# A change to a kernel

A Trainium2 kernel in Tile. Each change is traced through the code before it is run; then its result is given, and at the end why.

## The inputs

From the reference program:

~~~python
D_MODEL = 1024
BATCH = 1
SEQ = 256
DEPTH = 2
CHUNK = 64
Q_BLOCK = 128
N_GROUPS = 4
GROUP_WIDTH = D_MODEL // N_GROUPS
D_MIX = N_GROUPS * GROUP_WIDTH
HEAD_DIM = 64
N_HEADS_G = GROUP_WIDTH // HEAD_DIM
DIFF_D = HEAD_DIM // 2
Q_LORA = 256
KV_LORA = 128
QK_NOPE = 64
QK_ROPE = 32
V_HEAD = HEAD_DIM
ROPE_THETA = 10000.0
IDX_HEADS = 8
IDX_DIM = 32
TOPK_MAX = 256
BAND_CHUNKS = 8
REL_CLIP = 128
D_FF = 2816
N_EXPERTS = 8
TOP_K = 2
D_FF_EXPERT = 3584
N_DENSE = (DEPTH + 1) // 2
N_MOE = DEPTH // 2
EPS = 1e-6
IN_LAYOUT = (
    ('a_q', N_HEADS_G * 2 * DIFF_D), ('a_k', N_HEADS_G * 2 * DIFF_D), ('a_v', N_HEADS_G * 2 * DIFF_D),
    ('b_qd', Q_LORA), ('b_kvd', KV_LORA), ('b_kr', QK_ROPE),
    ('c_q', GROUP_WIDTH), ('c_k', GROUP_WIDTH), ('c_v', GROUP_WIDTH),
    ('c_qi', IDX_HEADS * IDX_DIM), ('c_ki', IDX_DIM), ('c_wi', IDX_HEADS),
    ('d_q', GROUP_WIDTH), ('d_k', GROUP_WIDTH), ('d_v', GROUP_WIDTH),
)
_drawn_inputs = setup_inputs
def setup_inputs(seed: int = 0) -> dict:
    key = jax.random.key(seed)
    ks = jax.random.split(key, 24)
    h = N_HEADS_G
    def nrm(k, shape, fan_in, s=1.0):
        return jax.random.normal(k, shape, jnp.float32) * (s * fan_in ** -0.5)
    def gain(k, shape):
        return 1.0 + 0.1 * jax.random.normal(k, shape, jnp.float32)
    return {
        'x': jax.random.normal(ks[0], (BATCH, SEQ, D_MODEL), jnp.float32),
        'c': jax.random.normal(ks[1], (BATCH, D_MODEL), jnp.float32),
        'ada_w': nrm(ks[2], (DEPTH, D_MODEL, 6 * D_MODEL), D_MODEL, 0.5),
        'ada_b': 0.02 * jax.random.normal(ks[3], (DEPTH, 6 * D_MODEL), jnp.float32),
        'mix_norm_g': gain(ks[4], (DEPTH, D_MODEL)),
        'ffn_norm_g': gain(ks[5], (DEPTH, D_MODEL)),
        'w_in': nrm(ks[6], (DEPTH, D_MODEL, D_IN), D_MODEL),
        'w_out': nrm(ks[7], (DEPTH, D_MIX, D_MODEL), D_MIX),
        'diff_lambda': 0.1 * jax.random.normal(ks[8], (DEPTH, 4, DIFF_D), jnp.float32),
        'diff_norm_g': gain(ks[9], (DEPTH, 2 * DIFF_D)),
        'mla_q_norm_g': gain(ks[10], (DEPTH, Q_LORA)),
        'mla_kv_norm_g': gain(ks[11], (DEPTH, KV_LORA)),
        'mla_w_uq': nrm(ks[12], (DEPTH, Q_LORA, h * (QK_NOPE + QK_ROPE)), Q_LORA),
        'mla_w_ukv': nrm(ks[13], (DEPTH, KV_LORA, h * (QK_NOPE + V_HEAD)), KV_LORA),
        'band_rel_bias': 0.2 * jax.random.normal(ks[14], (DEPTH, h, 2 * REL_CLIP + 1), jnp.float32),
        'ffn_w1': nrm(ks[15], (N_DENSE, D_MODEL, D_FF), D_MODEL),
        'ffn_w3': nrm(ks[16], (N_DENSE, D_MODEL, D_FF), D_MODEL),
        'ffn_w2': nrm(ks[17], (N_DENSE, D_FF, D_MODEL), D_FF),
        'moe_router': nrm(ks[18], (N_MOE, D_MODEL, N_EXPERTS), D_MODEL),
        'moe_w1': nrm(ks[19], (N_MOE, N_EXPERTS, D_MODEL, D_FF_EXPERT), D_MODEL),
        'moe_w3': nrm(ks[20], (N_MOE, N_EXPERTS, D_MODEL, D_FF_EXPERT), D_MODEL),
        'moe_w2': nrm(ks[21], (N_MOE, N_EXPERTS, D_FF_EXPERT, D_MODEL), D_FF_EXPERT),
        'final_norm_g': gain(ks[22], (D_MODEL,)),
    }
def setup_inputs(seed=0):
    import zlib
    import numpy as np
    out = dict(_drawn_inputs(seed))
    spreads = {}
    factors = {'diff_lambda': 3.77, 'mla_q_norm_g': 8.0, 'mla_kv_norm_g': 3.902, 'band_rel_bias': 3.832}
    for name, (base, spread) in spreads.items():
        noise = np.random.default_rng([zlib.crc32(name.encode()), seed]).standard_normal(out[name].shape)
        drawn = base * np.exp(spread * noise) if base else spread * noise
        out[name] = __import__('jax').numpy.asarray(drawn.astype(out[name].dtype))
    for name, factor in factors.items():
        out[name] = (out[name] * factor).astype(out[name].dtype)
    return out
~~~

## The kernel

This version passes the check below. Parts that the changes do not touch are left out, as marked.

~~~python
import math
from contextlib import ExitStack
import numpy as np
import concourse.bass as bass
import concourse.tile as tile
from concourse import mybir
from concourse._compat import with_exitstack
F32 = mybir.dt.float32
F32R = mybir.dt.float32r
BF = mybir.dt.bfloat16
I32 = mybir.dt.int32
U32 = mybir.dt.uint32
AF = mybir.ActivationFunctionType
ALU = mybir.AluOpType
AX = mybir.AxisListType
PSUM = bass.MemoryType.PSUM
P = 128
T = 256
D = 1024
KC = 8
# ... lines 21 to 23 left out
NE = 8
# ... lines 25 to 27 left out
S_C, S_MG, S_FG, S_AB, S_QG, S_KG, S_DG, N_S = 0, 8, 24, 40, 136, 140, 142, 144
C_TRI, C_IOTA, C_ALIBI, C_MASK, C_ROPE, N_C = 0, 128, 256, 1280, 1536, 1792
@with_exitstack
def trunk(ctx, tc, I, out):
    nc = tc.nc
    pe, act, dve, pool = nc.tensor, nc.scalar, nc.vector, nc.gpsimd
    const = ctx.enter_context(tc.tile_pool(name="const", bufs=1))
    ring = ctx.enter_context(tc.tile_pool(name="ring", bufs=NRAW))
    half = ctx.enter_context(tc.tile_pool(name="half", bufs=NHALF))
    main = ctx.enter_context(tc.tile_pool(name="main", bufs=1))
    ps = ctx.enter_context(tc.tile_pool(name="ps", bufs=1, space=PSUM))
    def bank(tag):
        return ps.tile([P, 512], F32, name=tag, tag=tag, bufs={"pj": 4, "sc": 2, "tp": 2}[tag])
    act.preload_act_table_set("natural_log_exp_and_others")
    def load(src, a, b):
        raw = ring.tile([P, 2048], F32, name="raw")
        v = raw[:, :a * b].rearrange("p (a b) -> p a b", a=a)
        nc.sync.dma_start(v, src)
        return v
    class Split:
        def __init__(self, v, a, b):
            self.per = max(1, 1024 // b)
            self.parts = []
            for k in range(0, a, self.per):
                n = min(self.per, a - k)
                hi = half.tile([P, 1024], F32R, name="hi")[:, :n * b].rearrange("p (a b) -> p a b", a=n)
                lo = half.tile([P, 1024], F32R, name="lo")[:, :n * b].rearrange("p (a b) -> p a b", a=n)
                act.copy(hi, v[:, k:k + n])
                dve.tensor_sub(lo, v[:, k:k + n], hi.bitcast(F32))
                self.parts.append((hi, lo))
        def __call__(self, k, c0, c1):
            hi, lo = self.parts[k // self.per]
            return hi[:, k % self.per, c0:c1], lo[:, k % self.per, c0:c1]
    def load_split(src, a, b):
        return Split(load(src, a, b), a, b)
    def rows(w, r0, nk, c0, c1):
        return w[r0:r0 + nk * P, c0:c1].rearrange("(k p) n -> p k n", p=P)
    class Acc:
        def __init__(self, tag):
            self.t = bank(tag)
            self.first = True
        def mm(self, o, lhsT, rhs, stop=False):
            pe.matmul(o, lhsT, rhs, start=self.first, stop=stop, skip_group_check=True)
            self.first = False
        def mm3(self, o, s, m, stop=False):
            self.mm(o, s[0], m[0])
            self.mm(o, s[0], m[1])
            self.mm(o, s[1], m[0], stop)
    def put_split(hi, lo, src):
        act.copy(hi, src)
        dve.tensor_sub(lo, src, hi.bitcast(F32))
    sm = const.tile([P, N_S], F32)
    nc.sync.dma_start(sm, I["small"])
    ident = const.tile([P, P], F32)
    nc.sync.dma_start(ident, I["ident"])
    x_raw = load(I["x"].rearrange("b (t p) d -> p (b t) d", p=P), 2, D)
    cz = const.tile([P, KC, 64], F32)
    dve.memset(cz, 0.0)
    sg = const.tile([P, KC], F32)
    act.activation(sg, sm[:, S_C:S_C + 8], AF.Exp, scale=-1.0)
    dve.tensor_scalar_add(sg, sg, 1.0)
    dve.reciprocal(sg, sg)
    dve.tensor_mul(cz[:, :, 32], sm[:, S_C:S_C + 8], sg)
    epst = const.tile([P, 1], F32)
# ... lines 92 to 97 stand in the diff
    class Ada:
        def __init__(self, l, m0, m1):
            self.l, self.m0, self.m1 = l, m0, m1
            self.todo = [(m, kh) for m in range(m0, m1) for kh in range(2)]
            self.acc = None
        def step(self):
            l, m0, m1 = self.l, self.m0, self.m1
            first = self.acc is None
            if first:
                self.acc = bank("pj")
            m, kh = self.todo.pop(0)
            w = load(rows(I["ada_w"][l], kh * 512, 4, m * 512, m * 512 + 512), 4, 512)
            for r in range(4):
                pe.matmul(self.acc[32 * r:32 * r + 32, :], cz[:, kh * 4 + r, 32 - (m - m0):64 - (m - m0)],
                          w[:, r, :], start=first, stop=not self.todo, skip_group_check=True,
                          tile_position=(0, 32 * r))
# ... lines 114 to 116 left out
            e = main.tile([P, 512], F32, name="rs")
# ... lines 118 to 133 left out
    def mod(l, i):
        return mods[l].rearrange("p m j -> p (m j)")[:, 8 * i:8 * i + 8]
    xT = const.tile([P, KC, T], F32)
    for t in range(2):
        for g in range(2):
            b = bank("tp").rearrange("p (k f) -> p k f", k=4)
            for k in range(4):
                pe.transpose(b[:, k], x_raw[:, t, (4 * g + k) * P:(4 * g + k + 1) * P], ident)
            dve.tensor_copy(xT[:, 4 * g:4 * g + 4, t * P:(t + 1) * P], b)
    def rsqrt_bcast(o, ms, n, f=1.0):
        u = main.tile([P, 2 * T], F32, name="rs")
        y, w = u[:, :n], u[:, T:T + n]
# ... lines 146 to 171 stand in the diff
            t = main.tile([P, T], F32, name="hn_t", bufs=2) if dst is None else dst[:, k]
            dve.tensor_mul(t, xT[:, k], rstd)
            yield t
    def modulate(l, gcol, ish, isc, ts, keep=None):
        A = main.tile([P, 8], F32, name="modA", bufs=2)
        dve.scalar_tensor_tensor(A, mod(l, isc), 1.0, sm[:, gcol:gcol + 8], op0=ALU.add, op1=ALU.mult)
        B = mod(l, ish)
        hi = main.tile([P, KC, T], F32R, name="hnh") if keep is None else None
# ... lines 180 to 193 stand in the diff
    xn = list(scaled(st.rstd(), xn))
    first = Ada(0, 0, 4)
    while first.todo:
        first.step()
    C = {}
    def constants_in():
        cst = load(I["cst"].rearrange("p (a n) -> p a n", a=1), 1, N_C)[:, 0]
        alibi = const.tile([P, 4, T], BF)
        dve.tensor_copy(alibi.rearrange("p h s -> p (h s)"), cst[:, C_ALIBI:C_ALIBI + 1024])
        mask = const.tile([P, T], F32)
        dve.tensor_copy(mask, cst[:, C_MASK:C_MASK + T])
        rope = const.tile([P, T], F32)
# ... lines 206 to 208 left out
        iota = const.tile([P, P], F32)
# ... lines 210 to 213 left out
    def mixer(l, wk, ts):
# ... lines 215 to 240 left out
        oTh = main.tile([P, KC, T], F32R, name="oTh")
        oTl = main.tile([P, KC, T], F32R, name="oTl")
        def attend(g, qk, ncomp, bias, v, rowed=False, extra=None, coef=None, post=None):
            for qt in range(2):
                n = P * (qt + 1)
                off = P if qt == 0 else 0
                sums = wk.tile([P, 8], F32, name="sums", bufs=2)
                probs = [None] * ncomp
# ... lines 249 to 252 left out
                for banks in turns:
                    accs = []
                    for js in banks:
                        acc = Acc("sc")
# ... lines 257 to 260 left out
                    for i in range(len(banks[0])):
                        for (acc, s), js in zip(accs, banks):
                            qk(acc, s[:, i], qt, js[i], n)
                    for (acc, s), js in zip(accs, banks):
# ... lines 265 to 267 left out
                        for i, j in enumerate(js):
                            dve.tensor_tensor_reduce(pr[:, i], s[:, i], bias(qt, j, off, n), scale=-1.0, scalar=-LOWEST,
                                                     op0=ALU.add, op1=ALU.min, accum_out=nm[:, i:i + 1])
                        for i, j in enumerate(js):
                            act.activation(pr[:, i], pr[:, i], AF.Exp, scale=-1.0, bias=nm[:, i:i + 1],
                                           accum_out=sums[:, j:j + 1])
                            probs[j] = pr[:, i]
# ... lines 275 to 289 stand in the diff
                    for h in range(4):
                        pe.transpose(b[:, h], probs[h][:, sb * P:sb * P + P], ident)
# ... lines 292 to 317 stand in the diff
                acc.mm(o, q[r:r + 64, h // 2, qt * P:qt * P + P], k[r:r + 64, h // 2, :n], True)
            return f
        def pair(c0, names, scale=1.0):
            aq, ak = Acc("pj"), Acc("pj")
            project(c0, c0 + 512, 4, [(aq, half2(aq)[:, 0], "fm", 0), (aq, half2(aq)[:, 1], "fm", 128),
                                      (ak, half2(ak)[:, 0], "fm", 256), (ak, half2(ak)[:, 1], "fm", 384)])
            k = wk.tile([P, 2, T], F32, name=names[1])
# ... lines 325 to 328 left out
            act.activation(q, half2(aq), AF.Copy, scale=scale)
# ... lines 330 to 338 left out
        def masked(qt, j, off, n):
# ... lines 340 to 358 left out
        dg = wk.tile([P, 1], F32, name="dg")
        dve.tensor_scalar_mul(dg, sm[:, S_DG + l:S_DG + l + 1], 1.0 - lam_init)
        sk = Acc("pj")
        raw = ring.tile([P, 2048], F32, name="raw")[:, :KC * 72].rearrange("p (k n) -> p k n", k=KC)
        nc.sync.dma_start(raw[:, :, :40], rows(w_in, 0, KC, 2208, 2248))
        nc.sync.dma_start(raw[:, :, 40:], rows(w_in, 0, KC, 1152, 1184))
        for k0 in range(0, KC, 4):
            w2_ = []
            for n in ("hi", "lo"):
                w2_.append(half.tile([P, 1024], F32R, name=n)[:, :512].rearrange("p (k n) -> p k n", k=4))
# ... lines 369 to 387 left out
        def indexer():
            for qt in range(2):
# ... lines 390 to 403 left out
                for i in range(8):
                    m8 = wk.tile([P, 8], F32, name="m8", bufs=2)
# ... lines 406 to 410 left out
        def group_c():
            cq, ck = pair(1184, ("cq", "ck"), 0.125)
            def slopes(acc, s, qt, js, off, n):
                acc.mm(s, ident_b, alibi[:, js.start:4:js.step, off:off + n])
            return lambda: attend(2, qk64(cq, ck), 4, lambda qt, j, off, n: sel[qt], cv, rowed=True, extra=slopes)
        def group_d():
            dq, dk = pair(2248, ("dq", "dk"), 0.125)
            adv = Acc("pj")
            project(2760, 3016, 8, [(adv, half2(adv)[:, 0], "tm0", 0), (adv, half2(adv)[:, 1], "tm1", 0)])
            vd = v_out("vd", adv)
            return lambda: attend(3, qk64(dq, dk), 4, lambda qt, j, off, n: rel[:, j, off:off + n], vd, rowed=True)
        def group_b():
            va, aqd = mixed(512, "va")
            qd = wk.tile([P, 2, T], F32, name="qd")
            act.copy(qd, half2(aqd))
            ab = Acc("pj")
            project(1024, 1152, 8, [(ab, half2(ab)[:, 0], "fm", 0)])
            kvd = wk.tile([P, 1, T], F32, name="kvd")
            act.copy(kvd, half2(ab)[:, 0:1])
            qnh = wk.tile([P, 2, T], F32R, name="qnh")
            qnl = wk.tile([P, 2, T], F32R, name="qnl")
            kvh = wk.tile([P, 1, T], F32R, name="kvh")
            kvl = wk.tile([P, 1, T], F32R, name="kvl")
# ... lines 434 to 440 stand in the diff
                for k in range(nk):
# ... lines 442 to 447 stand in the diff
            for k in range(2):
                w4 = wq_raw[:, k].rearrange("p (h n) -> p h n", h=4)
                for (o0, o1), (s0, s1) in (((0, 96), (0, 96)), ((96, 112), (80, 96)), ((112, 128), (64, 80))):
                    put_split(uqh[:, k, :, o0:o1], uql[:, k, :, o0:o1], w4[:, :, s0:s1])
            ukv = load_split(I["mla_w_ukv"][l].rearrange("(k p) n -> p k n", p=P), 1, 512)
            qb = wk.tile([96, 4, T], F32, name="qb")
            kb = wk.tile([96, 4, T], F32, name="kb")
            def turn(dst, src, nh):
                t1, t2 = (wk.tile([P, 512], F32, name="rl", bufs=2).rearrange("p (h n) -> p h n", h=2) for _ in range(2))
                dve.tensor_mul(t1[64:96, :nh], src[64:96], rope[64:96, None, :].to_broadcast([32, nh, T]))
                dve.tensor_mul(t2[64:96, :nh], src[96:128], rope[96:128, None, :].to_broadcast([32, nh, T]))
                dve.tensor_add(dst, t1[64:96, :nh], t2[64:96, :nh])
# ... lines 460 to 462 left out
            for h0 in range(0, 4, 2):
                a = Acc("pj")
                for h in range(2):
                    for k in range(2):
                        a.mm3(half2(a)[:, h], (uqh[:, k, h0 + h], uql[:, k, h0 + h]), (qnh[:, k], qnl[:, k]), k == 1)
                act.copy(qb[:64, h0:h0 + 2], half2(a)[:64])
                turn(qb[64:96, h0:h0 + 2], half2(a), 2)
            for h0 in range(0, 4, 2):
                a = Acc("pj")
                for h in range(2):
                    a.mm3(half2(a)[:, h], ukv(0, (h0 + h) * P, (h0 + h) * P + P), (kvh[:, 0], kvl[:, 0]), True)
                act.copy(kb[:64, h0:h0 + 2], half2(a)[:64])
            a = Acc("pj")
            uv = tuple(u.rearrange("p (h n) -> p h n", h=4)[:, :, 64:] for u in ukv(0, 0, 512))
            for t in range(2):
                a.mm3(half2(a)[:, t].rearrange("p (h n) -> p h n", h=4),
                      (kvh[:, 0, t * P:t * P + P], kvl[:, 0, t * P:t * P + P]), uv, True)
# ... lines 480 to 512 stand in the diff
        return scaled(st.rstd())
    def mix_out(l, oTh, oTl, tags):
        accs = [Acc(t) for t in tags]
        ys = [accs[k // 2].t[:, (k % 2) * T:(k % 2) * T + T] for k in range(KC)]
        order = [1, 0, 3, 2]
        for i, g in enumerate(order):
            w = load_split(rows(I["w_out"][l], g * 256, 2, 0, D), 2, D)
            for k in range(2):
                for d in range(KC):
                    accs[d // 2].mm3(ys[d], w(k, d * P, d * P + P), (oTh[:, 2 * g + k], oTl[:, 2 * g + k]),
                                     i == 3 and k == 1)
        return add_gated(ys, mod(l, 2))
    def dense(l, wk, ts):
# ... lines 526 to 529 left out
        w1, w3, w2 = I["ffn_w1"][0], I["ffn_w3"][0], I["ffn_w2"][0]
        gs = {}
        def hidden(s):
# ... lines 533 to 536 left out
            for f in range(2):
                acc = Acc("pj")
# ... lines 539 to 542 left out
                s1, gg = u[:, :T], u[:, T:]
# ... lines 544 to 550 left out
        def down(s):
            c = load_split(rows(w2, s * 256, 2, 0, D), 2, D)
            for f in range(2):
                for d in range(KC):
                    accs[d // 2].mm3(ys[d], c(f, d * P, d * P + P), gs[s][f], s == nst - 1 and f == 1)
# ... lines 556 to 562 left out
    with tc.tile_pool(name="wk", bufs=1) as wk:
# ... lines 564 to 567 left out
        ts = mix_out(0, *o, ["pj"] * 4)
        fill(2)
        ts = dense(0, wk, ts)
        fill(2)
        o = mixer(1, wk, ts)
        fill(16)
        ts = mix_out(1, *o, ["pj"] * 4)
    moe(tc, I, out, dict(locals()))
# ... lines 576 to 583 stand in the diff
        nc.sync.dma_start(rt, I["router"])
        acc = mk.tile([P, 2, D], F32, name="acc")
        for t in range(2):
            for g in range(2):
                b = bank("tp").rearrange("p (k f) -> p k f", k=4)
                for k in range(4):
                    pe.transpose(b[:, k], xT[:, 4 * g + k, t * P:(t + 1) * P], ident)
                act.copy(acc[:, t, g * 512:g * 512 + 512], b.rearrange("p k f -> p (k f)"))
        gfr = mk.tile([P, D], F32, name="gfr")
        for g in range(2):
            b = bank("tp").rearrange("p (k f) -> p k f", k=4)
            for k in range(4):
                pe.transpose(b[:, k], mod(1, 5)[:, 4 * g + k:4 * g + k + 1].to_broadcast([P, P]), ident)
            act.copy(gfr[:, g * 512:g * 512 + 512], b.rearrange("p k f -> p (k f)"))
        hn = mk.tile([P, KC, T], F32, name="xh")
        modulate(1, S_FG + 8, 3, 4, ts, keep=hn)
        lg = bank("tp")[:, :T]
        for kh in range(2):
            for r in range(4):
                pe.matmul(lg[32 * r:32 * r + 32], rt[:, kh * 4 + r], hn[:, kh * 4 + r], start=(kh == 0), stop=(kh == 1),
                          skip_group_check=True, tile_position=(0, 32 * r))
# ... lines 605 to 612 left out
        hth = main.tile([P, 2, D], F32R, name="hnh")
        htl = main.tile([P, 2, D], F32R, name="hnl")
        for t in range(2):
            for g in range(2):
                b = bank("pj").rearrange("p (k f) -> p k f", k=4)
                for k in range(4):
                    pe.transpose(b[:, k], hn[:, 4 * g + k, t * P:(t + 1) * P], ident)
                put_split(hth[:, t, g * 512:g * 512 + 512], htl[:, t, g * 512:g * 512 + 512],
                          b.rearrange("p k f -> p (k f)"))
        m8 = mk.tile([P, 2, 8], F32, name="m8")
        ix = mk.tile([P, 2, 8], U32, name="ix")
        ixf = mk.tile([P, 2, 8], F32, name="ixf")
        for t in range(2):
            dve.max(m8[:, t], lo_[:, t])
            dve.max_index(ix[:, t], m8[:, t], lo_[:, t])
        dve.tensor_copy(ixf, ix)
        oh = mk.tile([P, 2, 2, NE], F32, name="oh")
# ... lines 630 to 646 stand in the diff
        pp = Acc("tp")
        pv = pp.t[:, :24].rearrange("p (t e) -> p t e", t=3)
        pp.mm(pv[:, 0], tri_b, Sb[:, 0], True)
        pp.mm(pv[:, 1], ones_b, Sb[:, 0])
        pp.mm(pv[:, 1], tri_b, Sb[:, 1], True)
        pp.mm(pv[:, 2], ones_b, Sb[:, 0])
        pp.mm(pv[:, 2], ones_b, Sb[:, 1], True)
        pos = mk.tile([P, 3, NE], F32, name="pos")
        dve.tensor_copy(pos, pv)
        most = mk.tile([P, 1], F32, name="most")
        dve.tensor_reduce(most, pos[:, 2], AX.X, ALU.max)
        most_i = mk.tile([P, 1], I32, name="most_i")
        dve.tensor_copy(most_i, most)
        XG = {}
        def gather(pr):
            hot = mk.tile([P, 2, 2, P], F32R, name="hot", bufs=2)
            for e in range(2):
                for t in range(2):
                    dve.tensor_scalar(hot[:, t, e], iota, pos[:, t, 2 * pr + e:2 * pr + e + 1],
                                      S[:, t, 2 * pr + e:2 * pr + e + 1], op0=ALU.is_equal, op1=ALU.mult)
            where, names = (main, ("oTh", "oTl")) if pr % 2 == 0 else (mk, ("xh", "xl"))
            xh, xl = (where.tile([P, KC, T], F32R, name=n).rearrange("p k (e s) -> p k e s", e=2) for n in names)
            for k in range(KC):
                a = Acc("tp")
                v = a.t.rearrange("p (i e s) -> p i e s", i=2, e=2)
                for i, src in enumerate((hth, htl)):
                    for t in range(2):
# ... lines 674 to 680 stand in the diff
                    pe.transpose(b[:, t * P:t * P + P], hot[:, t, e].bitcast(F32), ident)
                dve.tensor_copy(st[:, e], b)
# ... lines 683 to 701 stand in the diff
                with tc.issue_after(last.ins):
                    act.preload_act_table_set("natural_log_exp_and_others")
            g = mk.tile([P, 512], F32, name="mg", bufs=2)
            dve.tensor_mul(g, h3, s1)
            return g
        def turn(g):
            b = bank("tp").rearrange("p (j s) -> p j s", j=4)
            for j in range(4):
                pe.transpose(b[:, j], g[:, j * P:j * P + P], ident)
            gh = mk.tile([P, 4, P], F32R, name="mgh", bufs=2)
            gl = mk.tile([P, 4, P], F32R, name="mgl", bufs=2)
            put_split(gh, gl, b)
            return gh, gl
        def down(e, c, gh, gl):
            if c == 0:
# ... lines 717 to 723 stand in the diff
                        oe[n].mm3(oe[n].t, (gh[:, jj], gl[:, jj]), ww(j, n * 512, n * 512 + 512),
# ... lines 725 to 768 stand in the diff
                    for t in range(2):
                        a.mm(a.t[:, :P], src[:, t, k * P:k * P + P], hot[:, t], i == 1 and t == 1)
                dve.tensor_copy(x[:, k], a.t[:, :P])
            oe = [Acc("sc"), Acc("sc")]
            for c in range(NC):
                hs = []
# ... lines 775 to 781 stand in the diff
                s1 = mk.tile([P, 512], F32, name="ms1", bufs=2)
                act.activation(s1, hs[0], AF.Silu)
                g = mk.tile([P, 512], F32, name="mg", bufs=2)
                dve.tensor_mul(g, hs[1], s1)
                b = bank("tp").rearrange("p (j s) -> p j s", j=4)
                for j in range(4):
                    pe.transpose(b[:, j], g[:, j * P:j * P + P], ident)
# ... lines 789 to 811 stand in the diff
        for t in range(2):
            fo = ring.tile([P, 2048], F32, name="raw")
            sq, o = fo[:, :D], fo[:, D:]
            ss = mk.tile([P, 1], F32, name="fss", bufs=2)
            act.activation(sq, acc[:, t], AF.Square, accum_out=ss)
            v = mk.tile([P, 1], F32, name="fv", bufs=2)
            dve.tensor_scalar(v, ss, 1.0 / D, EPS, op0=ALU.mult, op1=ALU.add)
            y = mk.tile([P, 1], F32, name="fy", bufs=2)
            act.activation(y, v, AF.Ln)
            act.activation(y, y, AF.Exp, scale=-0.5)
            z = mk.tile([P, 1], F32, name="fz", bufs=2)
            dve.tensor_mul(z, v, y)
# ... lines 824 to 831 stand in the diff
    return (np.arange(P)[:, None] < 64) & (np.arange(T)[None, :] >= 192)
def constants():
    cst = np.zeros((P, N_C), np.float32)
    i = np.arange(P)
    cst[:, C_TRI:C_TRI + P] = i[:, None] < i[None, :]
    cst[:, C_IOTA:C_IOTA + P] = i[None, :]
# ... lines 838 to 857 left out
    offset = np.clip(np.arange(P)[:, None] + P - np.arange(T)[None, :], -128, 128) + 128
# ... lines 859 to 879 left out
~~~

## The check

Each version is built for the chip and then run in the instruction-level simulator with its race detector on. The run must end, and the outputs must be finite and agree with the reference within bounds. A version can fail by a data race, a semaphore race, a deadlock, NaN or inf, wrong values, a read of memory that it has not written, or a refusal by the build. The simulator fills memory that was never written with NaN and refuses most reads of bytes that still belong to an earlier tile. Tile gives a tile its slot at its first write; tiles of one tag take their slots in the order in which the code first writes them, while other ready work may be reordered; a deadlock over slots is found when the kernel is built.

## Change 1, to the kernel above

~~~diff
--- before.py
+++ after.py
@@ -92,6 +92,10 @@
     dve.memset(epst, EPS)
     ones_d = const.tile([P, P], F32)
     dve.memset(ones_d, 1.0 / D)
+    blocks = const.tile([P, P], F32)
+    dve.memset(blocks, 0.0)
+    for i in range(0, P, 64):
+        dve.memset(blocks[i:i + 64, i:i + 64], 1.0 / 64)
     ident_b = const.tile([P, P], BF)
     dve.tensor_copy(ident_b, ident)
     mods = {l: const.tile([P, 12, 4], F32, name=f"mods{l}") for l in range(2)}
@@ -146,26 +150,19 @@
         act.activation(w, ms, AF.Ln, bias=epst, scale=f)
         act.activation(y, w, AF.Exp, scale=-0.5)
         dve.scalar_tensor_tensor(w, ms, EPS / f, y, op0=ALU.add, op1=ALU.mult)
-        dve.tensor_mul(w, w, y)
-        dve.tensor_scalar(w, w, -0.5 * f, 1.5, op0=ALU.mult, op1=ALU.add)
-        dve.tensor_mul(o, w, y)
+        dve.scalar_tensor_tensor(w, w, -0.5 * f, y, op0=ALU.mult, op1=ALU.mult)
+        dve.scalar_tensor_tensor(o, w, 1.5, y, op0=ALU.add, op1=ALU.mult)
     class Stats:
-        def __init__(self):
-            self.sum = main.tile([P, T], F32, name="sqs")
-            self.n = 0
+        def __init__(self, nk):
+            self.nk, self.n, self.ms = nk, 0, bank("tp")[:, :T]
         def add(self, x):
-            if self.n == 0:
-                act.activation(self.sum, x, AF.Square)
-            else:
-                sq = main.tile([P, T], F32, name="sq", bufs=2)
-                act.activation(sq, x, AF.Square)
-                dve.tensor_add(self.sum, self.sum, sq)
+            sq = main.tile([P, T], F32, name="sq", bufs=2)
+            act.activation(sq, x, AF.Square)
+            pe.matmul(self.ms, ones_d, sq, start=(self.n == 0), stop=(self.n == self.nk - 1))
             self.n += 1
         def rstd(self):
-            ms = bank("tp")[:, :T]
-            pe.matmul(ms, ones_d, self.sum, start=True, stop=True)
             o = main.tile([P, T], F32, name="rstd")
-            rsqrt_bcast(o, ms, T, 8.0 / self.n)
+            rsqrt_bcast(o, self.ms, T, 8.0 / self.nk)
             return o
     def scaled(rstd, dst=None):
         for k in range(KC):
@@ -180,14 +177,14 @@
         lo = main.tile([P, KC, T], F32R, name="hnl") if keep is None else None
         for k, t in enumerate(ts):
             if keep is not None:
-                dve.tensor_scalar(keep[:, k], t, A[:, k:k + 1], B[:, k:k + 1], op0=ALU.mult, op1=ALU.add)
+                act.activation(keep[:, k], t, AF.Identity, scale=A[:, k:k + 1], bias=B[:, k:k + 1])
                 continue
             u = main.tile([P, T], F32, name="hn_u", bufs=2)
             act.activation(hi[:, k], t, AF.Identity, scale=A[:, k:k + 1], bias=B[:, k:k + 1])
-            dve.tensor_scalar(u, t, A[:, k:k + 1], B[:, k:k + 1], op0=ALU.mult, op1=ALU.add)
+            act.activation(u, t, AF.Identity, scale=A[:, k:k + 1], bias=B[:, k:k + 1])
             dve.tensor_sub(lo[:, k], u, hi[:, k].bitcast(F32))
         return hi, lo
-    st = Stats()
+    st = Stats(KC)
     for k in range(KC):
         st.add(xT[:, k])
     xn = main.tile([P, KC, T], F32, name="oTh")
@@ -275,15 +272,15 @@
                 rs = wk.tile([P, 8], F32, name="rsum", bufs=2)
                 dve.reciprocal(rs[:, :ncomp], sums[:, :ncomp])
                 if coef is not None:
-                    cf = wk.tile([P, 4], F32, name="cf", bufs=2)
-                    dve.scalar_tensor_tensor(cf, sums[:, 0:8:2], coef, rs[:, 1:8:2], op0=ALU.mult, op1=ALU.mult)
+                    dve.tensor_scalar_mul(rs[:, 1:8:2], rs[:, 1:8:2], coef)
                     for h in range(4):
-                        dve.scalar_tensor_tensor(probs[2 * h], probs[2 * h + 1], cf[:, h:h + 1], probs[2 * h],
-                                                 op0=ALU.mult, op1=ALU.add)
+                        dve.tensor_scalar_mul(probs[2 * h], probs[2 * h], rs[:, 2 * h:2 * h + 1])
+                        dve.scalar_tensor_tensor(probs[2 * h], probs[2 * h + 1], rs[:, 2 * h + 1:2 * h + 2],
+                                                 probs[2 * h], op0=ALU.mult, op1=ALU.add)
                     probs = probs[0::2]
-                    r4 = rs[:, 0:8:2]
                 else:
-                    r4 = rs[:, :4]
+                    for h in range(4):
+                        dve.tensor_scalar_mul(probs[h], probs[h], rs[:, h:h + 1])
                 pts = []
                 for sb in range(qt + 1):
                     b = bank("tp").rearrange("p (h n) -> p h n", h=4)
@@ -292,26 +289,17 @@
                     pt = wk.tile([P, 4, P], F32, name="pt", bufs=2)
                     act.copy(pt, b)
                     pts.append(pt)
-                ob = bank("tp")[:, :256].rearrange("p (h d) -> p h d", h=4)
-                for h in range(4):
+                ob = bank("tp")[:, :256].rearrange("p (c n) -> p c n", c=2)
+                for c in range(2):
                     for sb in range(qt + 1):
-                        pe.matmul(ob[:, h], pts[sb][:, h], v[:, sb, h * 64:h * 64 + 64], start=(sb == 0),
-                                  stop=(sb == qt))
-                o = wk.tile([P, 4, 64], F32, name="o", bufs=2)
-                dve.tensor_mul(o, ob, r4[:, :, None].to_broadcast([P, 4, 64]))
+                        for i in range(2):
+                            h = 2 * c + i
+                            pe.matmul(ob[64 * i:64 * i + 64, c], v[:, sb, h * 64:h * 64 + 64], pts[sb][:, h],
+                                      start=(sb == 0), stop=(sb == qt), skip_group_check=True,
+                                      tile_position=(0, 64 * i))
                 if post is not None:
-                    o = post(o)
-                b = bank("tp")[:, :256].rearrange("p (c n) -> p c n", c=2)
-                of = o.rearrange("p h d -> p (h d)")
-                for c in range(2):
-                    pe.transpose(b[:, c], of[:, c * P:c * P + P], ident)
-                dh, dl = (x[:, 2 * g:2 * g + 2, qt * P:qt * P + P] for x in (oTh, oTl))
-                if g == 0:
-                    u = wk.tile([P, 2, P], F32, name="ou")
-                    dve.tensor_scalar_mul(u, b, dg)
-                    put_split(dh, dl, u)
-                else:
-                    put_split(dh, dl, b)
+                    ob = post(ob)
+                put_split(*(x[:, 2 * g:2 * g + 2, qt * P:qt * P + P] for x in (oTh, oTl)), ob)
         def qk64(q, k):
             def f(acc, o, qt, h, n):
                 r = 64 * (h % 2)
@@ -434,7 +422,7 @@
             qg = wk.tile([P, 2], F32, name="qg")
             dve.tensor_scalar_mul(qg, sm[:, S_QG + 2 * l:S_QG + 2 * l + 2], 96.0 ** -0.5)
             for src, nk, gain, dh, dl in ((qd, 2, qg, qnh, qnl), (kvd, 1, sm[:, S_KG + l:S_KG + l + 1], kvh, kvl)):
-                st = Stats()
+                st = Stats(nk)
                 for k in range(nk):
                     st.add(src[:, k])
                 rstd = st.rstd()
@@ -442,6 +430,8 @@
                     u = main.tile([P, T], F32, name="hn_u", bufs=2)
                     dve.scalar_tensor_tensor(u, src[:, k], gain[:, k:k + 1], rstd, op0=ALU.mult, op1=ALU.mult)
                     put_split(dh[:, k], dl[:, k], u)
+            return va, lambda: group_b2(qnh, qnl, kvh, kvl)
+        def group_b2(qnh, qnl, kvh, kvl):
             wq_raw = load(I["mla_w_uq"][l].rearrange("(k p) n -> p k n", p=P), 2, 384)
             uqh = half.tile([P, 1024], F32R, name="hi").rearrange("p (k h n) -> p k h n", k=2, h=4)
             uql = half.tile([P, 1024], F32R, name="lo").rearrange("p (k h n) -> p k h n", k=2, h=4)
@@ -480,33 +470,37 @@
             vb = v_out("vb", a)
             def qk_b(acc, o, qt, h, n):
                 acc.mm(o, qb[:, h, qt * P:qt * P + P], kb[:, h, :n], True)
-            return va, lambda: attend(1, qk_b, 4, masked, vb)
+            return lambda: attend(1, qk_b, 4, masked, vb)
         def group_a(va):
             aq, aks = pair(0, (None, "aks"))
             spread(aq, 32.0 ** -0.5)
             def qk_a(acc, o, qt, j, n):
                 acc.mm(o, mq[:, j, qt * P:qt * P + P], aks[:, j // 4, :n], True)
-            def post_a(o):
-                sq = wk.tile([P, 4, 64], F32, name="o2")
-                act.activation(sq, o, AF.Square)
-                ms = wk.tile([P, 4], F32, name="ms4")
-                dve.tensor_reduce(ms, sq, AX.X, ALU.add)
-                r = wk.tile([P, 4], F32, name="rs4")
-                rsqrt_bcast(r, ms, 4, 1.0 / 64)
-                o2 = wk.tile([P, 4, 64], F32, name="o3")
-                dve.tensor_mul(o2, o, r[:, :, None].to_broadcast([P, 4, 64]))
-                return o2
+            def post_a(ob):
+                sq = wk.tile([P, 256], F32, name="o2")
+                act.activation(sq, ob.rearrange("p c n -> p (c n)"), AF.Square)
+                ms = bank("tp")[:, :256]
+                pe.matmul(ms, blocks, sq, start=True, stop=True)
+                r = wk.tile([P, 256], F32, name="o3")
+                rsqrt_bcast(r, ms, 256)
+                u = wk.tile([P, 2, P], F32, name="ou")
+                dve.scalar_tensor_tensor(u, ob, dg, r.rearrange("p (c n) -> p c n", c=2), op0=ALU.mult, op1=ALU.mult)
+                return u
             return lambda: attend(0, qk_a, 8, lambda qt, j, off, n: alibi[:, j // 2, off:off + n], va, coef=nlam,
                                   post=post_a)
         indexer()
-        va, attend_b = group_b()
+        va, up_b = group_b()
+        attend_a = group_a(va)
+        attend_b = up_b()
+        attend_a()
         attend_b()
-        group_a(va)()
-        group_d()()
-        group_c()()
+        attend_d = group_d()
+        attend_d()
+        attend_c = group_c()
+        attend_c()
         return oTh, oTl
     def add_gated(ys, gate):
-        st = Stats()
+        st = Stats(KC)
         for k in range(KC):
             dve.scalar_tensor_tensor(xT[:, k], ys[k], gate[:, k:k + 1], xT[:, k], op0=ALU.mult, op1=ALU.add)
             st.add(xT[:, k])
@@ -576,8 +570,8 @@
 def moe(tc, I, out, L):
     nc = tc.nc
     pe, act, dve = nc.tensor, nc.scalar, nc.vector
-    ring, main, bank, Acc, load, load_split, rows, put_split, modulate, mod, ts, xT, ident, epst, sm = (
-        L[n] for n in "ring main bank Acc load load_split rows put_split modulate mod ts xT ident epst sm".split())
+    ring, main, bank, Acc, load, Split, rows, put_split, modulate, mod, ts, xT, ident, epst, sm = (
+        L[n] for n in "ring main bank Acc load Split rows put_split modulate mod ts xT ident epst sm".split())
     iota, tri_b, ones_b = (L["C"][n] for n in ("iota", "tri_b", "ones_b"))
     with tc.tile_pool(name="mk", bufs=1) as mk:
         rt = mk.tile([P, KC, 32], F32, name="rt")
@@ -630,17 +624,7 @@
         for t in range(2):
             for i in range(2):
                 dve.tensor_scalar(oh[:, t, i], iota[:, :NE], ixf[:, t, i:i + 1], None, op0=ALU.is_equal)
-        gt = mk.tile([P, 2, 2], F32, name="gt")
-        dve.tensor_sub(gt[:, :, 1], m8[:, :, 1], m8[:, :, 0])
-        act.activation(gt[:, :, 1], gt[:, :, 1], AF.Exp)
-        dve.tensor_scalar_add(gt[:, :, 0], gt[:, :, 1], 1.0)
-        dve.reciprocal(gt[:, :, 0], gt[:, :, 0])
-        dve.tensor_mul(gt[:, :, 1], gt[:, :, 1], gt[:, :, 0])
-        G = mk.tile([P, 2, NE], F32, name="G")
         S = mk.tile([P, 2, NE], F32, name="S")
-        for t in range(2):
-            dve.tensor_scalar(G[:, t], oh[:, t, 0], gt[:, t, 0:1], None, op0=ALU.mult)
-            dve.scalar_tensor_tensor(G[:, t], oh[:, t, 1], gt[:, t, 1:2], G[:, t], op0=ALU.mult, op1=ALU.add)
         dve.tensor_add(S, oh[:, :, 0], oh[:, :, 1])
         Sb = mk.tile([P, 2, NE], BF, name="Sb")
         dve.tensor_copy(Sb, S)
@@ -674,7 +658,7 @@
                         a.mm(v[:, i], src[:, t, k * P:k * P + P], hot[:, t], t == 1)
                 act.copy(xh[:, k], v[:, 0])
                 dve.tensor_copy(xl[:, k], v[:, 1])
-            st = mk.tile([P, 2, T], F32R, name="st", bufs=2)
+            st = mk.tile([P, 2, T], F32, name="st", bufs=2)
             for e in range(2):
                 b = bank("tp")[:, :T]
                 for t in range(2):
@@ -683,19 +667,34 @@
             XG[pr] = xh, xl, st
         NC = D_FFE // 512
         GS, OE = {}, {}
-        def up(w, e, c):
+        queue, loaded = [], []
+        def wants(kind, e, c):
+            w = I["moe_" + kind][0, e]
+            for i in range(2):
+                if kind == "w2":
+                    queue.append((rows(w, c * 512 + i * 256, 2, 0, D), 2, D))
+                else:
+                    queue.append((rows(w, i * 512, 4, c * 512, c * 512 + 512), 4, 512))
+        def ahead(n):
+            while len(loaded) < n and queue:
+                src, a, b = queue.pop(0)
+                loaded.append((load(src, a, b), a, b))
+        def take():
+            ahead(1)
+            return Split(*loaded.pop(0))
+        def up(e, c):
             xh, xl, _ = XG[e // 2]
             a = Acc("pj")
             for kh in range(2):
-                ww = load_split(rows(w, kh * 512, 4, c * 512, c * 512 + 512), 4, 512)
+                ww = take()
                 for k in range(4):
                     kk = kh * 4 + k
                     a.mm3(a.t, (xh[:, kk, e % 2], xl[:, kk, e % 2]), ww(k, 0, 512), kk == KC - 1)
             return a.t
         def up1(e, c):
-            return up(I["moe_w1"][0, e], e, c)
+            return up(e, c)
         def up3(e, c, h1):
-            h3 = up(I["moe_w3"][0, e], e, c)
+            h3 = up(e, c)
             s1 = mk.tile([P, 512], F32, name="ms1", bufs=2)
             last = act.activation(s1, h1, AF.Silu)
             if (e, c) == steps[-1]:
@@ -717,7 +716,7 @@
                 OE[e] = [Acc("sc"), Acc("sc")]
             oe = OE[e]
             for jh in range(2):
-                ww = load_split(rows(I["moe_w2"][0, e], c * 512 + jh * 256, 2, 0, D), 2, D)
+                ww = take()
                 for j in range(2):
                     jj = jh * 2 + j
                     for n in range(2):
@@ -725,44 +724,33 @@
                                   c == NC - 1 and jj == 3)
         def back(e):
             st = XG[e // 2][2]
+            os = []
             for n in range(2):
-                o = mk.tile([P, 512], F32, name="eo")
+                o = mk.tile([P, 512], F32, name="eo", bufs=2)
                 dve.tensor_mul(o, OE[e][n].t, gfr[:, n * 512:n * 512 + 512])
-                oh_ = mk.tile([P, 512], F32R, name="eoh", bufs=2)
-                ol_ = mk.tile([P, 512], F32R, name="eol", bufs=2)
-                put_split(oh_, ol_, o)
-                for t in range(2):
-                    a = Acc("tp")
-                    a.mm(a.t, st[:, e % 2, t * P:t * P + P], oh_)
-                    a.mm(a.t, st[:, e % 2, t * P:t * P + P], ol_, True)
+                os.append(o)
+            for t in range(2):
+                for n in range(2):
+                    b = bank("tp")
+                    pe.matmul(b, st[:, e % 2, t * P:t * P + P], os[n], start=True, stop=True)
                     d = acc[:, t, n * 512:n * 512 + 512]
-                    dve.scalar_tensor_tensor(d, a.t, G[:, t, e:e + 1], d, op0=ALU.mult, op1=ALU.add)
-        steps = [(e, c) for e in range(NE) for c in range(NC)]
-        gather(0)
-        g = up3(0, 0, up1(0, 0))
-        for i, (e, c) in enumerate(steps):
-            if e % 2 == 1 and c == 3 and e + 1 < NE:
-                gather(e // 2 + 1)
-            if i + 1 < len(steps):
-                h1 = up1(*steps[i + 1])
-            gT = turn(g)
-            if i + 1 < len(steps):
-                g = up3(*steps[i + 1], h1)
-            down(e, c, *gT)
-            if c == NC - 1:
-                back(e)
+                    dve.scalar_tensor_tensor(d, b, G[:, t, e:e + 1], d, op0=ALU.mult, op1=ALU.add)
+        def spare_load(src, a, b):
+            v = mk.tile([P, KC, T], F32, name="xh").rearrange("p k t -> p (k t)").rearrange("p (a b) -> p a b", a=a)
+            nc.sync.dma_start(v, src)
+            return v
         def beyond(e):
-            hot = mk.tile([P, 2, 2, P], F32R, name="hot", bufs=2)[:, :, 0]
+            hot = mk.tile([P, 2, P], F32R, name="bhot")
             for t in range(2):
                 at = mk.tile([P, 1], F32, name="bat", bufs=2)
                 dve.tensor_scalar_add(at, pos[:, t, e:e + 1], -float(P))
                 dve.tensor_scalar(hot[:, t], iota, at, S[:, t, e:e + 1], op0=ALU.is_equal, op1=ALU.mult)
-            st = mk.tile([P, 2, T], F32, name="st", bufs=2)[:, 0]
+            st = mk.tile([P, T], F32, name="bst")
             b = bank("tp")[:, :T]
             for t in range(2):
                 pe.transpose(b[:, t * P:t * P + P], hot[:, t].bitcast(F32), ident)
             dve.tensor_copy(st, b)
-            x = main.tile([P, KC, T], F32, name="oTh")[:, :, :P]
+            x = mk.tile([P, KC, T], F32, name="xl")[:, :, :P]
             for k in range(KC):
                 a = Acc("tp")
                 for i, src in enumerate((hth, htl)):
@@ -775,7 +763,7 @@
                 for w in (I["moe_w1"][0, e], I["moe_w3"][0, e]):
                     a = Acc("pj")
                     for kh in range(2):
-                        ww = load(rows(w, kh * 512, 4, c * 512, c * 512 + 512), 4, 512)
+                        ww = spare_load(rows(w, kh * 512, 4, c * 512, c * 512 + 512), 4, 512)
                         for k in range(4):
                             a.mm(a.t, x[:, kh * 4 + k], ww[:, k], kh == 1 and k == 3)
                     hs.append(a.t)
@@ -789,23 +777,56 @@
                 gT = mk.tile([P, 4, P], F32, name="mgh", bufs=2)
                 act.copy(gT, b)
                 for jh in range(2):
-                    ww = load(rows(I["moe_w2"][0, e], c * 512 + jh * 256, 2, 0, D), 2, D)
+                    ww = spare_load(rows(I["moe_w2"][0, e], c * 512 + jh * 256, 2, 0, D), 2, D)
                     for j in range(2):
                         for n in range(2):
                             oe[n].mm(oe[n].t, gT[:, jh * 2 + j], ww[:, j, n * 512:n * 512 + 512],
                                      c == NC - 1 and jh == 1 and j == 1)
             for n in range(2):
-                o = mk.tile([P, 512], F32, name="eo")
+                o = mk.tile([P, 512], F32, name="eo", bufs=2)
                 dve.tensor_mul(o, oe[n].t, gfr[:, n * 512:n * 512 + 512])
                 for t in range(2):
                     a = Acc("tp")
                     a.mm(a.t, st[:, t * P:t * P + P], o, True)
                     d = acc[:, t, n * 512:n * 512 + 512]
                     dve.scalar_tensor_tensor(d, a.t, G[:, t, e:e + 1], d, op0=ALU.mult, op1=ALU.add)
-        many = nc.values_load(most_i[0:1, 0:1], min_val=0, max_val=T)
-        with tc.If(many > P):
-            for e in range(NE):
-                beyond(e)
+        steps = [(e, c) for e in range(NE) for c in range(NC)]
+        wants("w1", 0, 0)
+        wants("w3", 0, 0)
+        for i, (e, c) in enumerate(steps):
+            if i + 1 < len(steps):
+                wants("w1", *steps[i + 1])
+                wants("w3", *steps[i + 1])
+            wants("w2", e, c)
+        gather(0)
+        gt = mk.tile([P, 2, 2], F32, name="gt")
+        dve.tensor_sub(gt[:, :, 1], m8[:, :, 1], m8[:, :, 0])
+        act.activation(gt[:, :, 1], gt[:, :, 1], AF.Exp)
+        dve.tensor_scalar_add(gt[:, :, 0], gt[:, :, 1], 1.0)
+        dve.reciprocal(gt[:, :, 0], gt[:, :, 0])
+        dve.tensor_mul(gt[:, :, 1], gt[:, :, 1], gt[:, :, 0])
+        G = mk.tile([P, 2, NE], F32, name="G")
+        for t in range(2):
+            dve.tensor_scalar(G[:, t], oh[:, t, 0], gt[:, t, 0:1], None, op0=ALU.mult)
+            dve.scalar_tensor_tensor(G[:, t], oh[:, t, 1], gt[:, t, 1:2], G[:, t], op0=ALU.mult, op1=ALU.add)
+        g = up3(0, 0, up1(0, 0))
+        for i, (e, c) in enumerate(steps):
+            if e % 2 == 1 and c == 3 and e + 1 < NE:
+                gather(e // 2 + 1)
+            if i + 1 < len(steps):
+                h1 = up1(*steps[i + 1])
+            gT = turn(g)
+            if i + 1 < len(steps):
+                g = up3(*steps[i + 1], h1)
+            down(e, c, *gT)
+            if c == NC - 1:
+                back(e)
+            if (e, c) == (3, NC - 1):
+                ahead(5)
+                many = nc.values_load(most_i[0:1, 0:1], min_val=0, max_val=T)
+                with tc.If(many > P):
+                    for x in range(NE):
+                        beyond(x)
         fg = ring.tile([P, 2048], F32, name="raw")[:, :D]
         fgi = I["final_norm_g"]
         nc.sync.dma_start(fg, bass.AP(tensor=fgi.tensor, offset=fgi.offset, ap=[[0, P], [1, D]]))
@@ -824,8 +845,10 @@
             dve.tensor_mul(z, z, y)
             dve.tensor_scalar(z, z, -0.5, 1.5, op0=ALU.mult, op1=ALU.add)
             dve.tensor_mul(z, z, y)
-            dve.scalar_tensor_tensor(o, acc[:, t], z, fg, op0=ALU.mult, op1=ALU.mult)
-            nc.sync.dma_start(out[0, t * P:t * P + P], o)
+            for n in range(0, D, 512):
+                dve.scalar_tensor_tensor(o[:, n:n + 512], acc[:, t, n:n + 512], z, fg[:, n:n + 512], op0=ALU.mult,
+                                         op1=ALU.mult)
+                nc.sync.dma_start(out[0, t * P:t * P + P, n:n + 512], o[:, n:n + 512])
 NRAW = 5
 NHALF = 4
 def hidden():
~~~

### Trace

1. Hunks in order.
- Constants: `blocks` [128,128] F32, zeroed, with two 64×64 squares of 1/64.
- `rsqrt_bcast`: three closing DVE ops become two.
- `Stats`: tag `sqs` goes; one `tp` bank accumulates over `nk` matmuls.
- `modulate`: two DVE affines move to ScalarE.
- `attend`: probabilities are normalised before the transpose; `ob` is produced feature-major; tags `o`, `cf` and the second transpose go.
- `group_b` is split; `group_a` projects before `group_b2`; `post_a` uses `blocks` and one more `tp` bank.
- `moe`: weight queue, gates moved after `gather(0)`, `st` F32, `eo` with two slots, `eoh`/`eol` gone, `beyond` on `bhot`, `bst`, `xh`, `xl`, and the `If` moved to step (3,6).
- Tail: output in two halves.

2. `rsqrt_bcast`. The old form is y·(1.5 − 0.5f·(ms+EPS/f)·y·y). The new one gives w·(−0.5f)·y, then (w+1.5)·y, which is the same expression. Its first `scalar_tensor_tensor` reads PSUM `ms` and SBUF `y`, so one PSUM input, which is legal. For n=256, `y` is `u[:, :256]` and `w` is `u[:, 256:512]`; they are disjoint.

3. `Stats` numbers. With nk=8, start holds at n=0 and stop at n=7; f = 8/8 = 1. With nk=2, f = 4, and the sum over 256 rows /1024·4 is the mean. With nk=1, f = 8, the mean over 128. Each caller adds exactly `nk` times: KC at the start and in `add_gated`, and `range(nk)` in `group_b`. The bank belongs to this group alone, so no other start clears its bits.

4. Can `Stats` hold a `tp` bank that something needs? In the first use the transposes come before it, and `rstd()` reads before `Ada(0,0,4)` begins. In `group_b` the two instances follow one another, each read by `rstd()` first. In `add_gated` the question is sharper: `dense` has its accumulators declared on left-out lines, and they may occupy both `tp` slots. Suppose they do. The matmul for k=0 then waits for a `tp` release, which needs the DVE reads `ys[4]`, `ys[5]` or `ys[6]`, `ys[7]`. ScalarE may fill two `sq` slots and stall on the third. The DVE loop writes `xT[:, k]` from `ys[k]`, the gate and `xT`, and awaits neither `sq` nor `ms`. All eight DVE ops run, the bank is freed, and PE goes on. No cycle even in that worst case.

5. `modulate`. `act.activation(u, t, AF.Identity, scale=A[:, k:k + 1], bias=B[:, k:k + 1])` matches the form of the `hi` line. The Trainium skill gives ACTIVATE as func(scale·in+bias) with per-partition pointer operands, so values hold to rounding. `keep` gets all eight columns before the router reads `hn`.

6. `attend`, coefficient path. Old: (p0 + p1·s0·coef/s1)/s0. New: p0/s0 + p1·coef/s1. `rs[:, 1:8:2]` is multiplied by coef once, before the loop; h=0 uses columns 0 and 1, h=3 uses 6 and 7. Equal. The else branch scales each head by `rs[:, h:h+1]`, whose rows are queries, as the rows of `probs` are.

7. `ob` matmuls. lhsT is `v` [128 keys, 64], rhs is `pts[sb][:, h]` [128 keys, 128 queries], out is partitions 64i..64i+63, columns of c. For qt=1, c=0: sb=0 starts i=0 on quadrants 0 and 1, then i=1 on quadrants 2 and 3; sb=1 adds to both. Then c=1 starts again in the same bank and clears the bits of c=0. Does that lose c=0? By the Trainium skill's PSUM page `first_mm` clears bits and not data, and c=0 has no further matmul. It closes. The tile position (0,64i) agrees with the output's start partition, and column tiles may share a bank.

8. Layout: h = 2c+i, row 64i+d, is the row the old transpose of `(h d)` gave, so `dg` and `oTh[:, 2g+c]` line up. `put_split` reads [128,2,128] into the same shape.

9. `post_a`. `ob` stays in one `tp` slot and `ms` takes the other. For qt=1 the order is b, b, ob, ms; both b's are freed by `act.copy(pt, b)`, which needs neither ob nor ms. `ms` is the mean square per head, since `blocks` is block diagonal. Every byte of `blocks` is written by the full memset first; the square at [64:128, 64:128] starts on partition 64. The last DVE op has `ob` in PSUM and `r` in SBUF: legal.

10. New order in `mixer`. `qnh`…`kvl` now live through `group_a`, and `mq`, `aks`, `va` through `group_b2`. Printed tags differ: `qb`, `kb`, `vb`, `aks`, `va`. `spread` and lines 460-462 are left out; nothing printed shows a shared tag. `attend_b = up_b()` receives the inner lambda, and its call runs the attention.

11. Weight queue. Queued: w1(0,0), w3(0,0), then for each step w1 next, w3 next, w2 current, two halves each. Taken: the opening `up1`, `up3`; each trip `up1`, `up3`, `down`. First trip: w1(0,1), w3(0,1), w2(0,0). Middle, i=27: w1(4,0), w3(4,0), w2(3,6). Last: w2(7,6) only. They match, as do the shapes 4×512 and 2×1024.

12. `ahead(5)` at i=27: `loaded` is empty, and five loads fill the five `raw` slots. The earlier occupants are freed by their splits, which come earlier. `beyond` uses `spare_load` and takes nothing from `ring`, so holding all five cannot block it.

13. Does `beyond` overwrite live data? `gather(2)`, at (3,3), is in `main` `oTh`/`oTl` and live. `gather(1)` was in `mk` `xh`/`xl`; its last reader is `up3(3,6)`, on trip 26. `gather(3)` comes at (5,3). So `xh` and `xl` are free at (3,6). `st` of pair 2 is untouched because `beyond` uses `bst`. Both `sc` banks were read by `back(3)`.

14. Live across the `If`: `g` of (4,0), one of two `mg` slots. `beyond` writes `mg` 56 times. Slots come from a free pool, so the second slot is reused after each `mul` and transpose; `g` need not be released. `h1` and `h3` were consumed in `up3`. No cycle.

15. Names. `G` is bound before the first `back`; `m8` and `oh` are still held. `Split` is a local of `trunk`, in the dictionary. Left-out router lines 605-612 cannot be checked for `load_split`. `st` and `os[n]` are both F32. Both `eo` tiles are read before the next `back`. Space: `mk` loses 8192 bytes and gains 4096; `main` loses 1024, `const` gains 512. The tail halves cover 0..1023.

16. No fault is found. The riskiest new access is the mid-kernel `If` writing `xh`/`xl`; `(main, ("oTh", "oTl")) if pr % 2 == 0` closes it, since only pair 1 used those tiles and is finished. What remains is unseen lines. The forecast is that it passes.

Verdict before the run: it passes the check (chance of passing: 80 in 100).

### Result

The version deadlocked.

~~~text
DeadlockException: Deadlock detected!
Tile hi_14334 (needed by I-14336, InstTensorCopy from kernel.py::55) is waiting for a slot of tag 'hi' (without tag= or offset=, a tile's tag is its name) of pool 'half' (bufs=4); all of that tag's slots are held by hi_14284, hi_14288, hi_14304, hi_14308.
Tile mg_10998 (needed by I-10906, BassTileConditionalBlock from kernel.py::827) is waiting for a slot of tag 'mg' (without tag= or offset=, a tile's tag is its name) of pool 'mk' (bufs=2); only 1 of that tag's slots is held (by mg_10820), but this control-flow block can't start until as many are free as its body uses.
Tile raw_14445 (needed by I-14446, InstDMACopy from kernel.py::45) is waiting for a slot of tag 'raw' (without tag= or offset=, a tile's tag is its name) of pool 'ring' (bufs=5); all of that tag's slots are held by raw_10886, raw_10888, raw_10890, raw_14400, raw_14423.
If the tiles on a line above must be live at the same time, raise bufs= for their tag or give some of them another tag.
  line 899, in kernel: with tile.TileContext(nc, schedule_with_timeline_sim=True) as tc:
~~~

## Trying a fix

The second line names the root: the conditional block needs as many free `mg` slots as its body uses, and `mg_10820` holds one of two. Before trip 27 reaches the `If`, `up3(4, 0)` has written `g`; its reader, `turn(g)`, comes on trip 28. `beyond` also allocates `mg` with two slots, so the block waits for `g`. `turn(g)` needs a `tp` bank, whose turn comes after the body's `tp` tiles. The `hi` and `raw` lines are likely the work behind the block piling up. The change set this off by moving the `If` into the loop. A repair can keep `g` outside the body's tags. `eo` has the same shape, and `back(3)` has finished with both slots. The body's other printed tags hold nothing needed after the block.

~~~diff
--- before.py
+++ after.py
@@ -770,5 +770,5 @@
                 s1 = mk.tile([P, 512], F32, name="ms1", bufs=2)
                 act.activation(s1, hs[0], AF.Silu)
-                g = mk.tile([P, 512], F32, name="mg", bufs=2)
+                g = mk.tile([P, 512], F32, name="eo", bufs=2)
                 dve.tensor_mul(g, hs[1], s1)
                 b = bank("tp").rearrange("p (j s) -> p j s", j=4)
~~~

The block no longer asks for `mg`, so `g` of (4,0) can stay live across it. Both `eo` slots come free once the matmuls of `back(3)` have run, and those precede the block. Inside the body each `eo` tile ends with its transposes or matmuls. Space does not grow. The remaining risk is a second fault in the moved block or in left-out lines that this deadlock hid; it weighs little. Chance of passing: 86 in 100.

The patched version passed the check.

The run confirms that keeping `mg` out of the body ends the deadlock, and the check reported no second fault behind it; the patched version was not run on a chip. The patch cures the fault for the check. It gives up nothing of the change: within the body the product now shares the two `eo` slots with `o`. That the `hi` and `raw` lines were only piled-up work remains likely, not proven line by line.

## Why change 1 failed

The deciding rule is in the message: a control-flow block "can't start until as many are free as its body uses". For the tiles that its body first writes, as many slots of their tag must be free before it starts as the body uses, so a slot held from before the block by another tile, as by `g` here, counts against the body even where the body could reuse one slot in turn. The order of first writes within `tp` then puts the release of `g` behind the block.

Before the change these lines were protected by their place: the `If` stood after the last `turn`, with no `mg` live.

On a chip. The build stops while the instructions are being ordered, so no program exists and nothing reaches a chip.

The trace in hindsight. Step 14 went wrong. It found the live `g` and the second use of `mg`, then closed with "the second slot is reused after each `mul` and transpose; `g` need not be released". That treats the block's tiles as taking slots one at a time, an assumption it did not check against the conditional being scheduled as one unit.

Step 16 named `xh`/`xl` as the riskiest access, whereas the tag held across the `If` was `mg`. Its reason, "only pair 1 used those tiles", is false as worded: `hn` took tag `xh` earlier and `gather(3)` takes both tags later. Neither is live at the block, so its conclusion for those tags stands. The recounts in step 14 (56 writes of `mg`), step 12 (the block at i=27) and step 15 (8192 and 4096 bytes in `mk`) hold.

To carry over. When a conditional block moves to a point in a loop where tiles are live, list each tag its body shares with them. For the tiles that its body first writes, the block waits until as many slots of their tag are free as its body uses. That wait is a deadlock when the release of a held slot that it needs is itself ordered behind the block.
